# A change to a kernel

A Trainium2 kernel in raw Bass. Each change is traced through the code before it is run; then its result is given, and at the end why.

## The inputs

From the reference program:

~~~python
D_MODEL = 1024
BATCH = 1
SEQ = 1024
DEPTH = 1
GRID_W = 64
CTX_LEN = 256
HY_WIDTH = 512
HY_ORDER = 2
HY_COLS = (HY_ORDER + 1) * HY_WIDTH
S5_WIDTH = 512
S5_GROUP = 16
S5_GROUPS = S5_WIDTH // S5_GROUP
S5_STATE = 64
MIX_WIDTH = HY_WIDTH + S5_WIDTH
IN_COLS = HY_COLS + S5_WIDTH
SHORT_CONV = 3
POS_EMB_DIM = 33
FILTER_WIDTH = 64
FILTER_OUT = HY_ORDER * 2 * HY_WIDTH
DECAY_FAST = 0.3
DECAY_SLOW = 1.5
DECAY_TARGET = 1e-2
N_EXPERTS = 16
EXPERT_FF = 2816
CAPACITY_FACTOR = 2
N_MOD = 6
NORM_EPS = 1e-6
kernel_name = "hybrid_hyena_s5_ec_dit_block"
~~~

The reference program's inputs, by name, type and shape:

~~~text
x: float32 [1, 1024, 1024]
c: float32 [1, 1024]
ctx: float32 [1, 256, 1024]
c_ctx: float32 [1024]
mod_w: float32 [1, 1024, 6144]
mod_b: float32 [1, 6144]
norm1_g: float32 [1, 1024]
norm2_g: float32 [1, 1024]
w_in: float32 [1, 1024, 2048]
w_out: float32 [1, 1024, 1024]
conv_w: float32 [1, 3, 1536]
conv_b: float32 [1, 1536]
hy_w1: float32 [1, 33, 64]
hy_b1: float32 [1, 64]
hy_freq: float32 [1, 2, 64]
hy_w2: float32 [1, 64, 64]
hy_b2: float32 [1, 64]
hy_w3: float32 [1, 64, 2048]
hy_b3: float32 [1, 2048]
hy_bias: float32 [1, 2, 512]
s5_lam_re: float32 [1, 2, 32, 64]
s5_lam_im: float32 [1, 2, 32, 64]
s5_log_step: float32 [1, 2, 32]
s5_b_re: float32 [1, 2, 32, 64, 16]
s5_b_im: float32 [1, 2, 32, 64, 16]
s5_c_re: float32 [1, 2, 32, 16, 64]
s5_c_im: float32 [1, 2, 32, 16, 64]
s5_d: float32 [1, 512]
s5_glu_w: float32 [1, 512, 512]
s5_glu_b: float32 [1, 512]
router_w: float32 [1, 1024, 16]
ex_w_gate: float32 [1, 16, 1024, 2816]
ex_w_up: float32 [1, 16, 1024, 2816]
ex_w_down: float32 [1, 16, 2816, 1024]
final_g: float32 [1024]
~~~

## The kernel

This version passes the check below. Parts that the changes do not touch are left out, as marked.

~~~python
import math
from contextlib import ExitStack
import concourse.bass as bass
import numpy as np
from concourse import mybir
F32 = mybir.dt.float32
F32R = mybir.dt.float32r
I32 = mybir.dt.int32
U32 = mybir.dt.uint32
ALU = mybir.AluOpType
ACT = mybir.ActivationFunctionType
AX = mybir.AxisListType
P = 128
D = 1024
SEQ = 1024
CTX = 256
TOK = CTX + SEQ
# ... lines 18 to 27 left out
XCH = SEQ // T
EPS = 1e-6
NE, FF, CAP = 16, 2816, 128
HALF = SEQ // 2
FEATS, FW = 33, 64
ROUND = 12582912.0
TURN = 6.2831845
INV_TURN = 1.0 / (2.0 * math.pi)
NEXP = 2 * (T + 1)
LAGS = (2 * T - 1) * NH
ROWS = {"c": (0, 8), "c_ctx": (8, 8), "norm1": (16, 8), "conv": (24, 36), "conv_b": (60, 12),
# ... lines 39 to 45 stand in the diff
        return m.reshape(4, P, -1).transpose(1, 0, 2)
    def blocks(mats):
        a = np.stack([tiles(m) for m in mats], 1)
# ... lines 49 to 61 stand in the diff
    fr = np.linspace(1e-4, bands - 1, bands)
    out["feats_t"] = np.concatenate([tt[None], np.cos(np.outer(fr, omega)), -np.sin(np.outer(fr, omega))]).astype(np.float32)
    deltas = np.abs(np.linspace(math.log(1e-2) / 0.3, math.log(1e-2) / 1.5, HY))
    out["decay"] = np.ascontiguousarray(np.exp(-np.outer(tt, deltas)).reshape(8, P, HY).transpose(1, 0, 2)).astype(np.float32)
    steps = np.concatenate([np.arange(T + 1), np.arange(T, -1, -1), np.arange(CH)])
    out["steps"] = np.tile(steps.astype(np.float32), (P, 1))
    out["identity"] = np.eye(P, dtype=np.float32)
# ... lines 69 to 78 left out
class Core:
    def __init__(self, nc, ctx, ins, consts, out):
# ... lines 81 to 83 left out
        self.ps = ctx.enter_context(nc.psum_tensor("psum", [P, 8, 512], F32))
        a = self.arena
        kb = 256
        def at(first, n, start=0):
            return a[:, int((start + first) * kb):int((start + first) * kb) + int(n * kb)]
        self.at = at
# ... lines 90 to 93 left out
        self.spec = at(88, 32).rearrange("p (a f c) -> p a f c", a=4, f=4)
        self.ring = at(120, 32).rearrange("p (s n) -> p s n", s=4)
# ... lines 96 to 118 left out
        self.spec_d = dram("scratch_spec", 2, 4, P, 2048)
        self.mod_d = dram("scratch_mod", 4, D)
        self.x1_d, self.x2_d = dram("scratch_x1", P, 8, HY), dram("scratch_x2", P, HQ, SEQ)
        self.z_u = nc.dram_tensor("scratch_u", (S5W, T, CH), F32).ap()
        self.z_y = nc.dram_tensor("scratch_y", (S5W, T, XCH), F32).ap()
        self.h2 = nc.dram_tensor("scratch_h2", (SEQ, D), F32).ap()
        self.moe = nc.dram_tensor("scratch_moe", (SEQ, D), F32).ap()
        self.stage_sems = []
    def over(self, name, first, n, dtype=F32R):
        return self.nc.alloc_sbuf_tensor_at(name, [P, n * 256], dtype, offset=self.base + first * 1024)[:, :]
# ... lines 129 to 136 left out
def prepare(k):
    nc, ps = k.nc, k.ps
    NC = 2 * PAIRS
    QA = 4
    NU, NSLOT = 24, 3
# ... lines 142 to 148 stand in the diff
    half = k.at(64, 4).rearrange("p (w c) -> p w c", w=2)
    fb = k.at(68, 8).rearrange("p (b w c) -> p b w c", b=2, w=2)
    ab = [k.at(at, 4).rearrange("p (w c) -> p w c", w=2) for at in (76, 140)]
    hid2 = k.at(80, 4)
    w3 = k.at(84, 8)
# ... lines 154 to 185 left out
    used, ev, tr, rowput, kload, kmm, kf, absd, summed, asum, accd, amm, afree, sdr, own, pown, hybin = (
        k.sem("a_" + n) for n in ("used", "ev", "tr", "rowput", "kload", "kmm", "kf", "abs", "summed", "asum", "acc", "amm", "afree", "sd", "own", "pown", "hyb"))
    aready, adone, cn, otd, epd, bdd, str_, lmm, sev, put_in, put_out, put_lw = (
        k.sem("s_" + n) for n in ("aready", "adone", "cneg", "ot", "ep", "bd", "tr", "lmm", "ev", "put_in", "put_out", "put_lw"))
    dmm, cp, done = (k.sem("d_" + n) for n in ("mm", "cp", "done"))
    wgot = [k.sem(f"a_w{s}") for s in range(NSLOT)]
    biasin = [k.sem(f"a_bias{s}") for s in range(2)]
    dgot = [k.sem(f"d_got{s}") for s in range(2)]
    sput = [k.sem(f"d_put{s}") for s in range(2)]
    row_banks = (6, 0)
    def table(eng, link, out, q, d, cre, cim, first, sign, s0, s1):
# ... lines 197 to 199 left out
        pr, pi = bcast(pre[:, cols, e], shape), bcast(pim[:, cols, e], shape)
# ... lines 201 to 204 left out
        eng.tensor_tensor(o[1], cr, pi, ALU.mult)
        eng.tensor_tensor(m0, ci, pi, ALU.mult)
        link(eng.tensor_tensor(m1, ci, pr, ALU.mult))
        eng.tensor_tensor(o[0], o[0], m0, ALU.subtract)
# ... lines 209 to 211 left out
    with nc.Block() as block:
        @block.sync
        def _(sp):
# ... lines 215 to 217 left out
            def unit(u):
                c4, kk = divmod(u, 8)
                if u >= NSLOT:
                    sp.wait_ge(used, u - NSLOT + 1)
                sp.dma_start(wbuf[:, u % NSLOT], wmod[:, kk, c4 * 2 * D:(c4 + 1) * 2 * D]).then_inc(wgot[u % NSLOT], 16)
# ... lines 223 to 227 left out
                for g in range(4):
                    n = c4 * 2 * D + g * 512
                    sp.dma_start(mod_rows[32 * g:32 * g + 1, c4 % 2, :], k.i["mod_b"][0:1, n:n + 512]).then_inc(biasin[c4 % 2], 16)
            def row_out(c4):
                sp.wait_ge(ev, c4 + 1)
# ... lines 233 to 245 stand in the diff
            rows_of("c", k.i["c"].rearrange("b (k p) -> (b k) p", p=P))
            rows_of("c_ctx", k.i["c_ctx"].rearrange("(k p) -> k p", p=P))
            rows_of("norm1", k.i["norm1_g"].rearrange("b (k p) -> (b k) p", p=P))
            rows_of("conv", k.i["conv_w"].rearrange("l w (k p) -> (l w k) p", p=P))
# ... lines 250 to 258 left out
            unit(0)
# ... lines 260 to 266 left out
            unit(1)
            unit(2)
            for u in range(3, 7):
                unit(u)
            dft(0)
            dft(1)
            bias(1)
            for u in range(7, 11):
                unit(u)
            hyb(0)
# ... lines 277 to 300 stand in the diff
        @block.gpsimd
        def _(pool):
            nc.gpsimd.memset(k.ones, 1.0).then_inc(ready, 1)
            pool.wait_ge(ready, 1)
# ... lines 305 to 329 left out
        def _(pe):
            def unit(u):
                c4, kk = divmod(u, 8)
                pe.wait_ge(wgot[u % NSLOT], 16 * (u // NSLOT + 1))
                if kk == 0 and c4:
                    pe.wait_ge(ev, c4)
                for g in range(4):
                    last = nc.tensor.matmul(ps[32 * g:32 * g + 32, 4, :], silu_c[:, kk, :], wbuf[:, u % NSLOT, g * 512:(g + 1) * 512], start=kk == 0, stop=kk == KD - 1)
                last.then_inc(used, 1)
# ... lines 339 to 346 left out
            def row_sums(order, j):
                pe.wait_ge(absd, 8 * order + j + 1)
                if order and j == 0:
                    pe.wait_ge(accd, 1)
                for w in range(2):
                    g = 2 * (j % 2) + w
                    last = nc.tensor.matmul(ps[32 * g:32 * g + 32, 5, :], k.ones[:, 0:32], ab[j % 2][:, w, :], start=j < 2, stop=j >= 6)
                last.then_inc(summed, 1)
            def column_sums(order):
                pe.wait_ge(accd, order + 1)
                pe.wait_ge(kf, 8 * order + 8)
                last = nc.tensor.matmul(ps[:, 6, :], sel, acc, start=True, stop=True)
                if order:
# ... lines 360 to 383 stand in the diff
                for i in range(4):
                    r, d = divmod(i, 2)
                    if i >= 2 or q:
                        pe.wait_ge(sev, 5 * q + max(i - 1, 0))
                    for a in range(QA):
                        last = nc.tensor.transpose(ps[:, 6 + i % 2, a * P:(a + 1) * P], ep[:, r, d, a, :], k.ident)
                    last.then_inc(str_, 1)
                pe.wait_ge(otd, q + 1)
                pe.wait_ge(bdd, q + 1)
                pe.wait_ge(sev, 5 * q + 3)
                o = [ps[32 * a:32 * a + 32, 6, 0:LAGS] for a in range(QA)]
                lhs = lambda r, d, a: bd[:, r, d * QA + a].rearrange("p w h -> p (w h)")
                for r in range(2):
                    for a in range(QA):
                        nc.tensor.matmul(o[a][:, 0:112], lhs(r, 1, a), ot[:, r, 1, a, NH:P], start=r == 0, stop=r == 1)
                for i, (r, d) in enumerate(((0, 0), (1, 0), (0, 1), (1, 1))):
                    for a in range(QA):
                        c = (ct[:, 0], cneg)[r]
                        nc.tensor.matmul(o[a][:, 112:128], lhs(r, d, a), c[:, d * PAIRS + QA * q + a, :], start=i == 0, stop=i == 3)
                for r in range(2):
                    for a in range(QA):
                        last = nc.tensor.matmul(o[a][:, 128:240], lhs(r, 0, a), ot[:, r, 0, a, 0:112], start=r == 0, stop=r == 1)
                last.then_inc(lmm, 1)
# ... lines 407 to 414 left out
            unit(0)
# ... lines 416 to 430 left out
            unit(1)
            pe.wait_ge(sine, 2)
            pe.wait_ge(kload, 48)
            for j in range(8):
# ... lines 435 to 437 left out
                if j:
                    row_sums(0, j - 1)
                unit(2 + j)
            pe.wait_ge(brawd, 1)
            pe.wait_ge(ev, 1)
            for b in range(4):
                last = nc.tensor.transpose(ps[:, 3, b * P:(b + 1) * P], mod_rows[:, 0, b * P:(b + 1) * P], k.ident)
# ... lines 445 to 464 stand in the diff
                if j:
                    row_sums(1, j - 1)
# ... lines 467 to 481 stand in the diff
            act.dma_start(feats, k.c["feats_t"]).then_inc(hload, 16)
            for i, src in enumerate((k.i["hy_b1"], k.i["hy_b2"], k.i["hy_freq"][0, 0:1], k.i["hy_freq"][0, 1:2])):
                act.dma_start(vec[:, i:i + 1], src.rearrange("l n -> n l")).then_inc(hload, 16)
            act.dma_start(w2, k.i["hy_w2"][0]).then_inc(hload, 16)
# ... lines 486 to 491 left out
            def absolute(order, j):
                n = 8 * order + j
                act.wait_ge(kf, n + 1)
                if n >= 2:
                    act.wait_ge(summed, n - 1)
                nc.scalar.activation(ab[j % 2], fb[:, j % 2], ACT.Abs).then_inc(absd, 1)
# ... lines 498 to 509 stand in the diff
                    act.wait_ge(str_, 4 * q + i + 1)
                    if q and i == 0:
                        act.wait_ge(put_in, 16 * q)
                    nc.scalar.activation(et[:, r, d], ps[:, 6 + i % 2, :].rearrange("p (a n) -> p a n", a=QA), ACT.Copy).then_inc(sev, 1)
                act.wait_ge(sev, 5 * q + 4)
                act.dma_start(k.s5_in[q], et.rearrange("p r d a n -> p (r d a n)")).then_inc(put_in, 16)
                act.wait_ge(lmm, q + 1)
                if q:
                    act.wait_ge(put_lw, 16 * q)
                nc.scalar.activation(lw, ps[:, 6, 0:LAGS], ACT.Copy).then_inc(sev, 1)
                act.wait_ge(sev, 5 * q + 5)
                act.dma_start(k.s5_local[QA * q:QA * q + QA].rearrange("a w n -> (a w) n"), lw).then_inc(put_lw, 16)
# ... lines 522 to 524 left out
            nc.scalar.activation(k.at(178.5, 4), ps[:, 2:4, :].rearrange("p b n -> p (b n)"), ACT.Copy).then_inc(brawd, 1)
            act.wait_ge(aready, 1)
            nc.scalar.activation(dt, lt[:, 64:96], ACT.Exp).then_inc(adone, 1)
            for j in range(8):
# ... lines 529 to 531 left out
                    nc.scalar.activation(sc[0], sc[0], ACT.Exp).then_inc(adone, 1)
                if j == 4:
                    act.wait_ge(aready, 3)
                    nc.scalar.activation(sc[1], sc[1], ACT.Sin, scale=TURN)
                    nc.scalar.activation(sc[2], sc[2], ACT.Sin, scale=TURN).then_inc(adone, 1)
# ... lines 537 to 556 stand in the diff
        def _(dve):
            link = Links(dve, own)
            def hidden(layer):
                dve.wait_ge(hmm, layer + 1)
                z = ps[0:FW, 6:8, :].rearrange("p b n -> p (b n)")
                link(ts(hid0, z, vec[:, layer:layer + 1], vec[:, 4 + layer:5 + layer], ALU.add, ALU.mult))
                link(ts(hid1, hid0, ROUND, ROUND, ALU.add, ALU.subtract))
                tt(hid1, hid0, hid1, ALU.subtract).then_inc(hready, 1)
            def kernel_rows(order, j):
# ... lines 566 to 575 left out
                tt(sd[:, 0, j, :], fw, bw, ALU.add)
                tt(sd[:, 1, j, :], bw, fw, ALU.subtract).then_inc(kf, 1)
            def add_bias_tap(order):
# ... lines 579 to 583 left out
                tt(sd[0:1, 0, 0, :], sd[0:1, 0, 0, :], t, ALU.add).then_inc(sdr, 1)
                if order == 0:
                    nc.vector.reciprocal(k.inv_row, ps[:, 6, :]).then_inc(afree, 1)
                else:
                    nc.vector.reciprocal(k.inv_col, ps[:, 7, 0:HQ]).then_inc(afree, 1)
            def mod_row(c4):
                dve.wait_ge(used, 8 * c4 + 8)
# ... lines 591 to 607 stand in the diff
                table(nc.vector, link, ep, q, d, bbar[:, 0], bbar[:, 1], (T + 2, 0), 1, t3, t4)
                if d:
                    nc.vector.tensor_copy(t3[:, 0:1], t4[:, 0:1]).then_inc(epd, 1)
            def diagonals(q):
                if q:
# ... lines 613 to 630 left out
            def steps1():
                for s in (sc[1], sc[2]):
                    link(ts(pre, s, ROUND, ROUND, ALU.add, ALU.subtract))
                    link(tt(s, s, pre, ALU.subtract))
                ts(w0, tau, float(T), None, ALU.mult).then_inc(aready, 1)
                dve.wait_ge(aready, 3)
                link(ts(w1s, w0, ROUND, ROUND, ALU.add, ALU.subtract))
                tt(k.tau8, w0, w1s, ALU.subtract)
# ... lines 639 to 644 left out
            def factors():
# ... lines 646 to 653 left out
                link(tt(q1, q1, w1s, ALU.subtract))
# ... lines 655 to 660 left out
            def scaled_inputs():
# ... lines 662 to 667 left out
                tt(bbar[:, 0], bbar[:, 0], sb[0], ALU.subtract)
# ... lines 669 to 700 left out
                kernel_rows(0, j)
                if j == 1:
                    dve.wait_ge(ctd, 1)
                if j in extras:
                    extras[j]()
# ... lines 706 to 745 stand in the diff
    NQ, A = 8, 2
    C, G = 2 * A, 2 * A
    chunks = [12, 13, 14, 15, 4, 5, 6, 7, 8, 9, 10, 11, 0, 1, 2, 3]
    NCT = len(chunks)
    units = [(n, s) for s in (2, 0, 1) for n in range(3)] + [(3, s) for s in (2, 0, 1)] + [(n, s) for n in range(4, NCT) for s in range(2)]
# ... lines 751 to 764 left out
    x_high, x_low = (k.over(f"p_x{n}", 48 + 32 * i, 32).rearrange("p (k t) -> p k t", k=KD) for i, n in enumerate(("high", "low")))
    c_high, c_low = (k.over(f"p_c{n}", 112 + 8 * i, 8).rearrange("p (k t) -> p k t", k=KD) for i, n in enumerate(("high", "low")))
# ... lines 767 to 802 left out
    with nc.Block() as block:
        @block.sync
        def _(sp):
# ... lines 806 to 891 left out
            sp.dma_start(k.ring[:, 0, :], k.c["dft_signal"][0].rearrange("p m k n -> p (m k n)")).then_inc(pre, 16)
# ... lines 893 to 899 left out
        def _(pe):
# ... lines 901 to 907 left out
            def product(i):
# ... lines 909 to 915 left out
                high, low = (c_high, c_low) if s == 2 else (x_high, x_low)
                for kk in range(KD):
                    nc.tensor.matmul(o, whigh[n % NW][:, kk], high[:, kk, t], start=kk == 0, stop=False)
                    nc.tensor.matmul(o, whigh[n % NW][:, kk], low[:, kk, t], start=False, stop=False)
# ... lines 920 to 930 left out
            def states(q):
# ... lines 932 to 937 left out
                for c in range(C):
                    d, a = divmod(c, A)
# ... lines 940 to 991 left out
        def _(act):
# ... lines 993 to 1001 left out
            def scaled(n):
# ... lines 1003 to 1005 left out
                nc.scalar.activation(xn[:, n % 2, :], xin[:, n % NX, :], ACT.Copy, scale=k.rstd[:, n:n + 1]).then_inc(norm, 1)
            def high_tile(n):
                act.wait_ge(ev, n + 1)
                high = c_high if n < 2 else x_high
                nc.scalar.activation(high[:, :, columns_of(n)], h[:, n % 2], ACT.Copy).then_inc(hhi, 1)
            def high_part(n):
# ... lines 1012 to 1014 left out
                nc.scalar.activation(whigh[n % NW], wraw[n % NW], ACT.Copy).then_inc(whi, 1)
            def middle(i):
# ... lines 1017 to 1024 left out
                elif 11 <= n < 15:
                    act.wait_ge(x2o[n - 11], 16)
                elif n == 15:
# ... lines 1028 to 1030 left out
            def keep(m):
# ... lines 1032 to 1036 left out
                nc.scalar.activation(k.v[:, 4 * r:4 * r + 4, q * P:(q + 1) * P], ps[:, turn_bank(m), :].rearrange("p (j c) -> p j c", j=4), ACT.Copy).then_inc(vev, 1)
            def sines(q):
                cos, sin = cs[q % 4]
                act.wait_ge(angs, q + 1)
                nc.scalar.activation(sin, sin, ACT.Sin, scale=TURN).then_inc(sins, 1)
                act.wait_ge(angc, q + 1)
                nc.scalar.activation(cos, cos, ACT.Sin, scale=TURN).then_inc(sins, 1)
            def states(q):
# ... lines 1045 to 1049 left out
                for c in range(C):
                    act.wait_ge(smm, q * C + c + 1)
                    nc.scalar.activation(bre[:, c, :], ps[:, 4 + c % 2, 0:CH], ACT.Copy)
                    nc.scalar.activation(bim[:, c, :], ps[:, 4 + c % 2, CH:2 * CH], ACT.Copy).then_inc(sev, 1)
            def outputs(q):
# ... lines 1055 to 1057 left out
                nc.scalar.activation(ys[q % 2].rearrange("p (a w) j -> p w a j", w=2), ps[:, 6:8, 0:A * P].rearrange("p w (a j) -> p w a j", a=A), ACT.Copy).then_inc(oev, 1)
# ... lines 1059 to 1091 left out
            sines(0)
            for i in range(7, len(units)):
# ... lines 1094 to 1097 left out
                if i == 8:
                    sines(1)
                if i == 9:
                    sines(2)
                if i >= 11 and i - 11 in range(0, 15, 3):
                    sines(3 + (i - 11) // 3)
# ... lines 1104 to 1111 left out
        def _(pool):
            for n in range(NT):
                high, low = (c_high, c_low) if n < 2 else (x_high, x_low)
                t = columns_of(n)
                pool.wait_ge(hhi, n + 1)
                nc.gpsimd.tensor_tensor(low[:, :, t], h[:, n % 2], high[:, :, t].bitcast(F32), ALU.subtract).then_inc(hlo, 1)
        flat = lambda x: x.rearrange("p c j -> p (c j)")
        @block.vector
        def _(dve):
# ... lines 1121 to 1138 left out
            def low_part(n):
                dve.wait_ge(whi, n + 1)
                tt(wlow[n % NW], wraw[n % NW], whigh[n % NW].bitcast(F32), ALU.subtract).then_inc(wlo, 1)
# ... lines 1142 to 1159 left out
            def keep(m):
                q, r = divmod(m, 2)
# ... lines 1162 to 1166 left out
            def unit(i):
                if i < 12:
                    inputs(i)
                else:
                    neighbours(i)
                if i - 1 in ends and ends[i - 1] + NW < NCT:
                    low_part(ends[i - 1] + NW)
                for m in turns.get(i, []):
                    if m < 8:
                        keep(m)
            def angles(q):
                cos, sin = cs[q % 4]
                if q == 3:
                    dve.wait_ge(uout[2], 16)
                for d in range(2):
                    cols = slice(d * PAIRS + A * q, d * PAIRS + A * q + A)
                    link(tt(sin[:, A * d:A * d + A, :], bcast(k.tau8[:, cols], [P, A, CH]), k.steps[:, NEXP:NEXP + CH].unsqueeze(1).to_broadcast([P, A, CH]), ALU.mult))
                link(ts(turn_t, sin, ROUND, ROUND, ALU.add, ALU.subtract))
                link(tt(sin, sin, turn_t, ALU.subtract))
                ts(cos, sin, 0.25, None, ALU.add).then_inc(angs, 1)
                dve.wait_ge(angs, q + 1)
                link(ts(turn_t, cos, ROUND, ROUND, ALU.add, ALU.subtract))
                tt(cos, cos, turn_t, ALU.subtract).then_inc(angc, 1)
# ... lines 1190 to 1195 left out
            def turn_in(q):
                cos, sin = cs[q % 4]
# ... lines 1198 to 1204 left out
                tt(t1, bre, cos, ALU.mult)
                tt(t3, bim, sin, ALU.mult)
                tt(t2, bim, cos, ALU.mult)
                link(tt(t4, bre, sin, ALU.mult))
                tt(t1, t1, t3, ALU.add)
                link(tt(t2, t2, t4, ALU.subtract))
# ... lines 1211 to 1215 left out
            def turn_back(q):
                cos, sin = cs[q % 4]
                (bre, bim), (t1, t2) = bu[q % 2], t12[q % 2]
                tt(t1, bre, cos, ALU.mult)
                tt(t3, bim, sin, ALU.mult)
                tt(t2, bre, sin, ALU.mult)
                link(tt(t4, bim, cos, ALU.mult))
                tt(t1, t1, t3, ALU.subtract)
# ... lines 1224 to 1237 left out
            unit(0)
            unit(1)
            evacuate(4)
            unit(2)
# ... lines 1242 to 1244 left out
            unit(3)
# ... lines 1246 to 1249 left out
            unit(4)
# ... lines 1251 to 1253 left out
            unit(5)
            unit(6)
            unit(7)
            angles(1)
            unit(8)
            factors(0)
            angles(2)
            for q in range(NQ):
                i = 8 + 3 * q
                turn_in(q)
                unit(i + 1)
                scans(q)
                turn_back(q)
                unit(i + 2)
# ... lines 1268 to 1271 left out
                unit(i + 3)
            for i in range(33, len(units)):
                unit(i)
def long_convs(k):
    nc, ps = k.nc, k.ps
    g = k.at(48, 32).rearrange("p (a f c) -> p a f c", a=4, f=4)
    half = k.at(152, 8).rearrange("p (b w c) -> p b w c", b=2, w=2)
# ... lines 1279 to 1281 left out
    ring = [k.sem(f"l_ring{s}") for s in range(4)]
    sgot = [k.sem(f"l_spec{f}") for f in range(4)]
    mm, cp, own, done, inv, fin = (k.sem("l_" + n) for n in ("mm", "cp", "own", "done", "inv", "fin"))
# ... lines 1285 to 1287 left out
    with nc.Block() as block:
        @block.sync
        def _(sp):
            def signal(f):
                sp.dma_start(k.ring[:, f, :], k.c["dft_signal"][f].rearrange("p m k n -> p (m k n)")).then_inc(ring[f], 16)
            def inverse(i):
                sp.dma_start(k.ring[:, i, :], k.c["dft_inverse"][i].rearrange("p k n -> p (k n)")).then_inc(ring[i], 16)
            def spectra(order, f):
                sp.dma_start(k.spec[:, :, f, :], k.spec_d[order, f].rearrange("p (a c) -> p a c", a=4)).then_inc(sgot[f], 16)
# ... lines 1297 to 1302 left out
            for i in range(4):
                sp.wait_ge(mm, i + 1)
                inverse(i)
                if i:
                    sp.wait_ge(done, i)
                    spectra(1, i - 1)
            sp.wait_ge(done, 4)
# ... lines 1310 to 1324 left out
            sp.wait_ge(done, 8)
# ... lines 1326 to 1330 left out
        def _(pe):
            def forward(order, f, mats):
                m = k.ring[:, f, :].rearrange("p (m k n) -> p m k n", m=4, k=4)
                for mat in mats:
                    for kk in range(4):
                        last = nc.tensor.matmul(ps[:, bank(order, f) + mat, :], m[:, mat, kk, :], k.v[:, 4 * (mat % 2) + kk, :], start=kk == 0, stop=kk == 3)
                return last
            def backward(order, n, kks):
                par, tile = divmod(n, 4)
                for cs in range(2):
                    m = k.ring[:, 2 * par + cs, :].rearrange("p (k n) -> p k n", k=4)
# ... lines 1342 to 1346 left out
            for order in range(2):
                loads = 16 * (2 * order)
                for f in range(4):
                    if order or f:
                        pe.wait_ge(ring[f], loads + 16 if f or not order else 32)
                    if f >= 2:
                        pe.wait_ge(done, 4 * order + f - 1)
# ... lines 1354 to 1360 left out
                pe.wait_ge(done, 4 * order + 3)
                pe.wait_ge(ring[0], loads + 16)
                pe.wait_ge(ring[1], loads + 32)
                for n in range(4):
                    backward(order, n, (0, 1, 2))
                pe.wait_ge(done, 4 * order + 4)
                for n in range(4):
                    par, tile = divmod(n, 4)
                    for cs in range(2):
                        m = k.ring[:, cs, :].rearrange("p (k n) -> p k n", k=4)
# ... lines 1371 to 1374 left out
                pe.wait_ge(ring[2], loads + 32)
                pe.wait_ge(ring[3], loads + 32)
# ... lines 1377 to 1380 left out
        def _(act):
            for order in range(2):
                for f in range(4):
                    i = 4 * order + f
                    act.wait_ge(mm, i + 1)
                    if i >= 2:
                        act.wait_ge(done, i - 1)
                    b = bank(order, f)
                    nc.scalar.activation(half[:, f % 2, 0, :], ps[:, b + 1, :], ACT.Copy)
                    nc.scalar.activation(half[:, f % 2, 1, :], ps[:, b + 3, :], ACT.Copy).then_inc(cp, 1)
# ... lines 1391 to 1395 left out
            for kk in (3, 0, 1):
                nc.scalar.activation(k.w_high[kk], k.wo[:, kk, :], ACT.Copy).then_inc(whi, 1)
            for q in range(4):
                act.wait_ge(fin, 13 + q)
                nc.scalar.activation(k.x_high[q], k.x2t[:, q, :], ACT.Copy).then_inc(xhi, 1)
        @block.vector
        def _(dve):
            link = Links(dve, own)
            tt = nc.vector.tensor_tensor
            def combine(order, f):
                i = 4 * order + f
                dve.wait_ge(cp, i + 1)
                dve.wait_ge(sgot[f], 16 * order + 16)
                b = bank(order, f)
                co, so = half[:, f % 2, 0, :], half[:, f % 2, 1, :]
                re, um, reb, umb = (u[:, i, :] for i in range(4))
                tt(re, ps[:, b, :], co, ALU.add)
                tt(umb, ps[:, b, :], co, ALU.subtract)
                tt(um, ps[:, b + 2, :], so, ALU.add)
                link(tt(reb, ps[:, b + 2, :], so, ALU.subtract))
                for bar, (a, m) in enumerate(((re, um), (reb, umb))):
                    kre, kim = k.spec[:, 2 * bar, f, :], k.spec[:, 2 * bar + 1, f, :]
                    t0, t1, t2, t3 = (u[:, 4 + i, :] for i in range(4))
                    tt(t0, a, kre, ALU.mult)
                    tt(t1, m, kim, ALU.mult)
                    tt(t2, m, kre, ALU.mult)
                    link(tt(t3, a, kim, ALU.mult))
                    tt(a, t0, t1, ALU.add)
                    link(tt(m, t2, t3, ALU.subtract))
                if order == 1 and f == 0:
                    dve.wait_ge(inv, 8)
                tt(g[:, 0, f, :], re, umb, ALU.add)
                tt(g[:, 1, f, :], um, reb, ALU.add)
                tt(g[:, 2, f, :], re, umb, ALU.subtract)
                tt(g[:, 3, f, :], um, reb, ALU.subtract).then_inc(done, 1)
                dve.wait_ge(done, i + 1)
            def gated(n):
                par, tile = divmod(n, 4)
# ... lines 1434 to 1436 left out
            def low_weights(i, kk):
                dve.wait_ge(whi, i + 1)
                tt(k.w_low[kk], k.wo[:, kk, :], k.w_high[kk].bitcast(F32), ALU.subtract).then_inc(wlo, 1)
            def low_rows(q):
                dve.wait_ge(xhi, q + 1)
                tt(k.x_low[q], k.x2t[:, q, :], k.x_high[q].bitcast(F32), ALU.subtract).then_inc(xlo, 1)
            for f in range(4):
                combine(0, f)
# ... lines 1445 to 1448 left out
            for f in range(4):
                combine(1, f)
# ... lines 1451 to 1468 left out
def output_and_route(k):
    nc, ps = k.nc, k.ps
# ... lines 1471 to 1476 left out
    y_high, y_low = ([k.over(f"g_y{n}{q}", at + 4 * q, 4) for q in range(4)] for n, at in (("high", 16), ("low", 56)))
# ... lines 1478 to 1494 left out
    with nc.Block() as block:
# ... lines 1496 to 1516 left out
        def _(act):
            nc.scalar.activation(w_high[2], wo[:, 2, :], ACT.Copy).then_inc(whi, 1)
            r = ROWS["glu_b"][0]
            for n in range(8):
                q, h = divmod(n, 2)
# ... lines 1522 to 1525 left out
            for q in range(4):
                act.wait_ge(fin, 2 * q + 2)
                nc.scalar.activation(y_high[q], y5[:, q, :], ACT.Copy).then_inc(yhi, 1)
                nc.scalar.activation(w_high[4 + q], wo[:, 4 + q, :], ACT.Copy).then_inc(whi, 1)
            def squares(n):
                m, h = divmod(n, 2)
# ... lines 1532 to 1540 left out
            def turned(m):
# ... lines 1542 to 1544 left out
                nc.scalar.activation(h2t, ps[:, 0:2, :].rearrange("p b n -> p (b n)"), ACT.Copy).then_inc(tev, 1)
# ... lines 1546 to 1555 left out
        def _(pool):
            for i, kk in enumerate((2, 4, 5, 6, 7)):
                pool.wait_ge(whi, i + 1)
                nc.gpsimd.tensor_tensor(w_low[kk], wo[:, kk, :], w_high[kk].bitcast(F32), ALU.subtract).then_inc(wlo, 1)
        @block.tensor
        def _(pe):
            def products(n, tiles):
                m, h = divmod(n, 2)
# ... lines 1564 to 1585 left out
            for n in range(8):
                q, h = divmod(n, 2)
# ... lines 1588 to 1618 left out
        def _(dve):
            link = Links(dve, own)
            for n in range(8):
                q, h = divmod(n, 2)
# ... lines 1623 to 1626 left out
            for q in range(4):
                dve.wait_ge(yhi, q + 1)
                nc.vector.tensor_tensor(y_low[q], y5[:, q, :], y_high[q].bitcast(F32), ALU.subtract).then_inc(ylo, 1)
            dve.wait_ge(xg, 32)
            def residual(n):
                m, h = divmod(n, 2)
# ... lines 1633 to 1666 left out
            nc.vector.tensor_tensor(lg, z, bcast(mx, [P, 8, NE]), ALU.subtract).then_inc(ex, 1)
# ... lines 1668 to 1685 left out
            nc.vector.tensor_scalar(ib, both[:, 3, 1], float(HALF), None, ALU.add)
# ... lines 1687 to 1690 left out
            link(nc.vector.tensor_tensor(ia, ia, ib, ALU.subtract))
# ... lines 1692 to 1694 left out
class Weights:
# ... lines 1696 to 1699 left out
    NS, NHI = 6, 3
# ... lines 1701 to 1723 left out
def experts(k):
    nc, ps = k.nc, k.ps
# ... lines 1726 to 1729 left out
    low = [k.over(f"w_low{s}", 16 * s, 16) for s in range(NS)]
# ... lines 1731 to 1742 left out
    used, hi_done, lo_done, idxr, gat, xtr, xev, silu, amul, atr, ahi, alo, yev, put, spared = (
        k.sem("e_" + n) for n in ("used", "high", "low", "idx", "gather", "xtr", "xev", "silu", "amul", "atr", "ahi", "alo", "yev", "put", "spared"))
# ... lines 1745 to 1753 left out
    with nc.Block() as block:
# ... lines 1755 to 1791 left out
        def _(pe):
# ... lines 1793 to 1807 left out
            def products(e, last_e):
                pe.wait_ge(xev, e + 1)
                for n in range(UNITS):
                    pe.wait_ge(lo_done, e * UNITS + n + 1)
                    h, l = high[n % NHI], low[n % NS]
# ... lines 1813 to 1826 left out
                    else:
# ... lines 1828 to 1831 left out
                        for i in range(tiles[d]):
                            f = 4 * d + i
                            a = slice(f * P, (f + 1) * P)
                            for x, m, first in ((at_h, h, True), (at_h, l, False), (at_l, h, False)):
                                for half in range(2):
                                    last = nc.tensor.matmul(ps[:, 6 + half, :], x[:, a], m[:, i * D + half * 512:i * D + (half + 1) * 512],
# ... lines 1838 to 1848 left out
        def _(act):
            def high_part(e, n):
# ... lines 1851 to 1853 left out
                nc.scalar.activation(high[n % NHI][:, 0:w], raw[n % NS][:, 0:w], ACT.Copy).then_inc(hi_done, 1)
            def high_tokens(e):
                act.wait_ge(xtr, e + 1)
                nc.scalar.activation(xt_h, ps[:, 4:6, :].rearrange("p b n -> p (b n)"), ACT.Copy).then_inc(xhi, 1)
            def step(e, last_e):
                for n in range(UNITS):
                    if n + 2 < UNITS:
                        high_part(e, n + 2)
                    elif not last_e:
                        high_part(e + 1, n + 2 - UNITS)
                    if n % 4 == 2 and n < DOWN:
                        c, w = n // 4, chunks[n // 4][1]
                        act.wait_ge(used, multiplied(e, n - 1))
                        if c:
                            act.wait_ge(amul, e * NCW + c)
                        nc.scalar.activation(sg[:, 0:w], two(0, w), ACT.Silu).then_inc(silu, 1)
                    if n % 4 == 1 and 5 <= n <= DOWN + 1:
                        c = n // 4 - 1
                        act.wait_ge(atr, e * NCW + c + 1)
                        nc.scalar.activation(at_h[:, at_cols(c)], two(4, chunks[c][1]), ACT.Copy).then_inc(ahi, 1)
                    if n == XT_AT + 1 and not last_e:
                        high_tokens(e + 1)
# ... lines 1876 to 1878 left out
            experts_of(act, step)
        @block.vector
        def _(dve):
            def low_part(e, n):
                dve.wait_ge(hi_done, e * UNITS + n + 1)
                w = elements(n)
                nc.vector.tensor_tensor(low[n % NS][:, 0:w], raw[n % NS][:, 0:w], high[n % NHI][:, 0:w].bitcast(F32), ALU.subtract).then_inc(lo_done, 1)
            def low_tokens(e):
                dve.wait_ge(xhi, e + 1)
                nc.vector.tensor_tensor(xt_l, ps[:, 4:6, :].rearrange("p b n -> p (b n)"), xt_f, ALU.subtract).then_inc(xev, 1)
            def step(e, last_e):
                for n in range(UNITS):
                    if n + 1 < UNITS:
                        low_part(e, n + 1)
                    elif not last_e:
                        low_part(e + 1, 0)
                    if n and n % 4 == 0 and n <= DOWN:
                        c, w = n // 4 - 1, chunks[n // 4 - 1][1]
                        dve.wait_ge(silu, e * NCW + c + 1)
                        dve.wait_ge(used, multiplied(e, n - 1))
                        if c:
                            dve.wait_ge(atr, e * NCW + c)
                        nc.vector.tensor_tensor(act_[:, 0:w], sg[:, 0:w], two(2, w), ALU.mult).then_inc(amul, 1)
                    if n % 4 == 1 and 5 <= n <= DOWN + 1:
                        c = n // 4 - 1
                        dve.wait_ge(ahi, e * NCW + c + 1)
                        nc.vector.tensor_tensor(at_l[:, at_cols(c)], two(4, chunks[c][1]), at_f[:, at_cols(c)], ALU.subtract).then_inc(alo, 1)
                    if n == XT_AT + 1 and not last_e:
                        low_tokens(e + 1)
                dve.wait_ge(used, multiplied(e, UNITS - 1))
                dve.wait_ge(idxr, 2 * e + 1)
                nc.vector.scalar_tensor_tensor(ye, ps[:, 6:8, :].rearrange("p b n -> p (b n)"), k.gate_t[:, which(e)], k.bc[:, k.G2, :], ALU.mult, ALU.mult).then_inc(yev, 1)
# ... lines 1911 to 1913 left out
            experts_of(dve, step)
# ... lines 1915 to 1950 left out
def build(nc, ins, consts, out, until=99):
    with ExitStack() as ctx:
# ... lines 1953 to 1957 left out
        k.x_high, k.x_low = ([k.over(f"g_x{n}{q}", at + 4 * q, 4) for q in range(4)] for n, at in (("high", 112), ("low", 32)))
# ... lines 1959 to 1969 left out
def kernel(**inputs):
# ... lines 1971 to 1976 left out
    for name in _INS:
        a = _np.ascontiguousarray(inputs[name])
        arrays[f"in_{name}"] = a
        ins[name] = nc.dram_tensor(f"in_{name}", a.shape, _mybir.dt.from_np(a.dtype), kind="ExternalInput").ap()
    for name, a in shape_constants().items():
        arrays[f"const_{name}"] = a
        consts[name] = nc.dram_tensor(f"const_{name}", a.shape, _mybir.dt.from_np(a.dtype), kind="ExternalInput").ap()
    out = nc.dram_tensor("out", (1, SEQ, D), _mybir.dt.float32, kind="ExternalOutput").ap()
# ... lines 1985 to 1987 left out
~~~

## The check

Each version is built for the chip and then run in the instruction-level simulator with its race detector on. The run must end, and the outputs must be finite and agree with the reference within bounds. A version can fail by a data race, a semaphore race, a deadlock, NaN or inf, wrong values, a read of memory that it has not written, or a refusal by the build. The simulator fills memory that was never written with NaN and refuses most reads of bytes that still belong to an earlier tile. The race detector takes semaphore waits and drains, with what follows from them, as order. Queue order serves between TensorE's matmuls and transposes, except in the row-tile case below; on another engine it does not order a compute instruction's write after an earlier compute instruction's read, whatever the distance. It also counts as data races, when nothing orders them, two engines on one PSUM bank and 32-partition quadrant, reads included; two matmuls from different row tiles of one tiling mode into one bank and quadrant; and two Pool instructions in which different Q7 cores both read or both write the same 16 partitions, the cores being counted from each operand's start partition. A wait on an engine's compute instruction covers its earlier compute instructions. Most reads of SBUF or PSUM bytes last written under another tensor's name are refused, padding included.

## Change 1, to the kernel above

~~~diff
--- before.py
+++ after.py
@@ -39,7 +39,8 @@
         "d": (72, 4), "glu_b": (76, 4), "mod_b": (80, 16)}
 NROWS = 96
 def shape_constants():
-    f = np.arange(HALF, dtype=np.float64)
+    low = np.arange(HALF // 2, dtype=np.float64)
+    f = np.concatenate([low, HALF - 1 - low])
     tp = np.arange(HALF, dtype=np.float64)
     out = {}
     def tiles(m):
@@ -49,13 +50,16 @@
         return np.ascontiguousarray(a.reshape(P, 4, 4, 4, P).transpose(3, 0, 1, 2, 4)).astype(np.float32)
     def ang(shift):
         return [2 * np.pi * np.outer(2 * tp + par + shift, f + 0.5) / (2 * SEQ) for par in range(2)]
-    even, odd = ang(0.0)
-    out["dft_filter"] = blocks([np.cos(even), np.cos(odd), np.sin(even), np.sin(odd)])
+    quarter = [2 * np.pi * np.outer(4 * low + r, low + 0.5) / (2 * SEQ) for r in range(4)]
+    cos, sin = ([fn(a) for a in quarter] for fn in (np.cos, np.sin))
+    mats = np.stack([sin[0], sin[2], sin[1], sin[3], cos[1], -cos[3], cos[0], cos[2], cos[1], cos[3], sin[1], -sin[3]])
+    mats = mats.reshape(2, 6, 2, P, 2, P).transpose(4, 0, 3, 1, 2, 5)
+    out["dft_filter"] = np.ascontiguousarray(mats.reshape(4, P, 6, 2, P)).astype(np.float32)
     even, odd = ang(0.5)
     out["dft_signal"] = blocks([np.cos(even), np.cos(odd), np.sin(even), np.sin(odd)])
     inv = [fn(a).T / SEQ for a in (even, odd) for fn in (np.cos, np.sin)]
     out["dft_inverse"] = np.ascontiguousarray(np.stack([tiles(m) for m in inv])).astype(np.float32)
-    t = np.concatenate([np.arange(0, SEQ, 2), np.arange(1, SEQ, 2)])
+    t = np.concatenate([np.arange(r, SEQ, 4) for r in range(4)])
     tt = np.linspace(0.0, 1.0, SEQ, dtype=np.float32)[t].astype(np.float64)
     bands = (FEATS - 1) // 2
     omega = 2.0 * np.pi * t / SEQ
@@ -142,7 +146,8 @@
     tt, ts, stt = nc.vector.tensor_tensor, nc.vector.tensor_scalar, nc.vector.scalar_tensor_tensor
     sd = k.greg.rearrange("p (w j c) -> p w j c", w=2, j=8)
     ring = k.at(32, 16).rearrange("p (s n) -> p s n", s=2)
-    spec = k.at(48, 16).rearrange("p (s a c) -> p s a c", s=2, a=4)
+    spec = [k.at(48, 16).rearrange("p (s a c) -> p s a c", s=2, a=4)] * 3 + [k.at(84, 16).rearrange("p (s a c) -> p s a c", s=2, a=4)]
+    even_p, even_m = ([k.at(at, 2) for at in ats] for ats in ((72, 76), (74, 78)))
     raw = k.at(48, 8)
     hid0, hid1 = (k.at(56 + 4 * i, 4)[0:FW, :] for i in range(2))
     feats = k.at(64, 4)[0:FEATS, :]
@@ -233,13 +238,15 @@
                 for g in range(4):
                     r, h = divmod(4 * (c4 - 1) + g, 2)
                     sp.dma_start(k.mod_d[r:r + 1, h * 512:h * 512 + 512], mod_rows[32 * g:32 * g + 1, c4 % 2, :]).then_inc(rowput, 16)
-            def dft(g):
-                if g >= 2:
-                    sp.wait_ge(dmm, 2 * (g - 2) + 2)
-                sp.dma_start(ring[:, g % 2, :], k.c["dft_filter"][g % 4].rearrange("p m k n -> p (m k n)")).then_inc(dgot[g % 2], 16)
-            def spec_out(g):
-                sp.wait_ge(done, 2 * g + 2)
-                sp.dma_start(k.spec_d[g // 4, g % 4], spec[:, g % 2].rearrange("p a c -> p (a c)")).then_inc(sput[g % 2], 16)
+            def dft(h):
+                if h >= 2:
+                    sp.wait_ge(dmm, 3 * (h - 2) + 3)
+                sp.dma_start(ring[:, h % 2, 0:1536], k.c["dft_filter"][h % 4].rearrange("p m k n -> p (m k n)")).then_inc(dgot[h % 2], 16)
+            def spec_out(i):
+                order, g = divmod(i, 2)
+                sp.wait_ge(done, 6 * i + 6)
+                for s in (1, 0):
+                    sp.dma_start(k.spec_d[order, 2 * s + g], spec[i][:, s].rearrange("p a c -> p (a c)")).then_inc(sput[s], 16)
             def hyb(order):
                 sp.wait_ge(absd, 8 * order + 7)
                 sp.dma_start(fb[0:1, 0, 0, :], k.i["hy_bias"][0, order:order + 1, :]).then_inc(hybin, 16)
@@ -277,24 +284,29 @@
             unit(11)
             unit(12)
             bias(2)
-            for g in range(4):
-                unit(13 + 2 * g)
-                if g < 2:
-                    dft(g + 2)
-                spec_out(g)
-                if g < 3:
-                    unit(14 + 2 * g)
+            unit(13)
+            dft(2)
+            unit(14)
+            unit(15)
+            dft(3)
+            unit(16)
+            spec_out(0)
+            unit(17)
+            unit(18)
             row_out(1)
             dft(4)
+            unit(19)
+            unit(20)
             dft(5)
-            for u in range(20, NU):
+            spec_out(1)
+            for u in range(21, NU):
                 unit(u)
             hyb(1)
             row_out(2)
-            for g in range(4, 8):
-                if g + 2 < 8:
-                    dft(g + 2)
-                spec_out(g)
+            dft(6)
+            dft(7)
+            spec_out(2)
+            spec_out(3)
             for s in range(2):
                 sp.wait_ge(sput[s], 64)
             sp.wait_ge(rowput, 128)
@@ -360,24 +372,20 @@
                     for q in range(HQ):
                         last = nc.tensor.matmul(ps[:, 7, q:q + 1], acc[:, q * P:(q + 1) * P], sel[:, 0:1], start=True, stop=True)
                 last.then_inc(amm, 1)
-            def matrix(g, mat):
-                m = ring[:, g % 2, :].rearrange("p (m k n) -> p m k n", m=4, k=4)
-                for kk in range(4):
-                    last = nc.tensor.matmul(ps[:, mat, :], m[:, mat, kk, :], sd[:, mat // 2, 4 * (mat % 2) + kk, :], start=kk == 0, stop=kk == 3)
-                return last
-            def sines(g, between=None):
-                pe.wait_ge(dgot[g % 2], 16 * (g // 2 + 1))
-                if g:
-                    pe.wait_ge(done, 2 * g - 1)
-                matrix(g, 2)
-                if between:
-                    between()
-                matrix(g, 3).then_inc(dmm, 1)
-            def cosines(g):
-                if g:
-                    pe.wait_ge(done, 2 * g)
-                matrix(g, 0)
-                matrix(g, 1).then_inc(dmm, 1)
+            def step(i):
+                h, s = i // 3, i % 6
+                pe.wait_ge(dgot[h % 2], 16 * (h // 2 + 1))
+                if i >= 3:
+                    pe.wait_ge(done, i - 2)
+                m = ring[:, h % 2, 0:1536].rearrange("p (m k n) -> p m k n", m=6, k=2)
+                seq = sd[:, 0 if s >= 3 else 1]
+                for b in range(2):
+                    r = 2 * b + (1 if s % 3 else 0)
+                    o = ps[:, 1 + s % 3 if s % 3 else b, :]
+                    for kk in range(2):
+                        last = nc.tensor.matmul(o, m[:, 2 * (s % 3) + b, kk, :], seq[:, 2 * r + kk, :],
+                                                start=kk == 0 and (b == 0 or s % 3 == 0), stop=kk == 1 and (b == 1 or s % 3 == 0))
+                last.then_inc(dmm, 1)
             def quarter(q):
                 pe.wait_ge(afree, q // 2 + 1)
                 pe.wait_ge(epd, q + 1)
@@ -445,20 +453,22 @@
             last.then_inc(tr, 1)
             pe.wait_ge(kf, 8)
             pe.wait_ge(colsd, 3)
-            sines(0, lambda: row_sums(0, 7))
+            step(0)
+            row_sums(0, 7)
+            unit(10)
+            step(1)
             column_sums(0)
-            unit(10)
+            unit(11)
+            step(2)
             pe.wait_ge(sdr, 1)
-            cosines(0)
-            unit(11)
-            for g in range(1, 4):
-                sines(g)
-                unit(10 + 2 * g)
-                cosines(g)
-                unit(11 + 2 * g)
-                if g % 2:
-                    quarter(g // 2)
-            pe.wait_ge(done, 8)
+            units_at = {3: 12, 4: 13, 6: 14, 7: 15, 9: 16, 10: 17}
+            for i in range(3, 12):
+                step(i)
+                if i in units_at:
+                    unit(units_at[i])
+                if i % 6 == 5:
+                    quarter(i // 6)
+            pe.wait_ge(done, 12)
             pe.wait_ge(sev, 10)
             for j in range(8):
                 kernel_rows(1, j)
@@ -467,15 +477,18 @@
                 if j < 6:
                     unit(18 + j)
             pe.wait_ge(kf, 16)
-            sines(4, lambda: row_sums(1, 7))
+            step(12)
+            row_sums(1, 7)
+            step(13)
             column_sums(1)
+            step(14)
             pe.wait_ge(sdr, 2)
-            cosines(4)
-            for g in range(5, 8):
-                sines(g)
-                cosines(g)
-                if g % 2:
-                    quarter(g // 2)
+            step(15)
+            step(16)
+            quarter(2)
+            for i in range(17, 24):
+                step(i)
+            quarter(3)
         @block.scalar
         def _(act):
             act.dma_start(w1, k.i["hy_w1"][0]).then_inc(hload, 16)
@@ -498,12 +511,11 @@
             def total(order):
                 act.wait_ge(summed, 8 * order + 8)
                 nc.scalar.activation(acc, ps[:, 5, :], ACT.Copy).then_inc(accd, 1)
-            def half_of(g, pos):
-                i, pair = 2 * g + pos, 1 - pos
+            def half_of(i):
                 act.wait_ge(dmm, i + 1)
-                if i >= 2:
-                    act.wait_ge(done, i - 1)
-                nc.scalar.activation(half[:, pair, :], ps[:, 2 * pair + 1, :], ACT.Copy).then_inc(cp, 1)
+                if i >= 6:
+                    act.wait_ge(done, i - 5)
+                nc.scalar.activation(half[:, (i // 3) % 2, :], ps[:, 1, :], ACT.Copy).then_inc(cp, 1)
             def quarter(q):
                 for i in range(4):
                     r, d = divmod(i, 2)
@@ -537,20 +549,22 @@
                 if j == 6:
                     act.wait_ge(used, 8)
                     nc.scalar.activation(mod_rows[:, 0, :], ps[:, 4, :], ACT.Copy).then_inc(ev, 1)
+            half_of(0)
             total(0)
-            for g in range(4):
-                half_of(g, 0)
-                half_of(g, 1)
-                if g % 2:
-                    quarter(g // 2)
+            half_of(3)
+            quarter(0)
+            half_of(6)
+            half_of(9)
+            quarter(1)
             for j in range(8):
                 absolute(1, j)
+            half_of(12)
             total(1)
-            for g in range(4, 8):
-                half_of(g, 0)
-                half_of(g, 1)
-                if g % 2:
-                    quarter(g // 2)
+            half_of(15)
+            quarter(2)
+            half_of(18)
+            half_of(21)
+            quarter(3)
             act.wait_ge(put_in, 64)
             act.wait_ge(put_lw, 64)
         @block.vector
@@ -591,17 +605,33 @@
                 dve.wait_ge(biasin[c4 % 2], 64)
                 r = mod_rows[:, c4 % 2, :]
                 tt(r, ps[:, 4, :], r, ALU.add).then_inc(ev, 1)
-            def combine(g, pos):
-                i, pair = 2 * g + pos, 1 - pos
-                dve.wait_ge(cp, i + 1)
-                if g >= 2:
-                    dve.wait_ge(sput[g % 2], 16 * (g // 2))
-                o, h, b = spec[:, g % 2], half[:, pair, :], ps[:, 2 * pair, :]
-                tt(o[:, pair, :], b, h, ALU.add)
-                if pair == 0:
-                    tt(o[:, 2, :], b, h, ALU.subtract).then_inc(done, 1)
+            def even(i):
+                h = i // 3
+                dve.wait_ge(cp, h + 1)
+                if h % 2:
+                    dve.wait_ge(summed, 8 * (i // 12) + 7)
+                tt(even_p[h % 2], ps[:, 0, :], half[:, h % 2, :], ALU.add)
+                tt(even_m[h % 2], ps[:, 0, :], half[:, h % 2, :], ALU.subtract).then_inc(done, 1)
+                dve.wait_ge(done, i + 1)
+            def odd(i):
+                group, s = i // 6, i % 6
+                dve.wait_ge(dmm, i + 1)
+                o, b = spec[group][:, (s + 2) % 3], ps[:, 1 + s % 3, :]
+                if group in (1, 2) and s < 3:
+                    dve.wait_ge(sput[s - 1], 16 * group)
+                if s == 1:
+                    tt(o[:, 1, :], b, even_p[0], ALU.add)
+                    tt(o[:, 3, :], b, even_p[0], ALU.subtract).then_inc(done, 1)
+                elif s == 2:
+                    tt(o[:, 1, :], b, even_m[0], ALU.subtract)
+                    tt(o[:, 3, :], b, even_m[0], ALU.add).then_inc(done, 1)
+                elif s == 4:
+                    tt(o[:, 0, :], even_p[1], b, ALU.add)
+                    tt(o[:, 2, :], even_p[1], b, ALU.subtract).then_inc(done, 1)
                 else:
-                    tt(o[:, 3, :], h, b, ALU.subtract).then_inc(done, 1)
+                    tt(o[:, 0, :], even_m[1], b, ALU.add)
+                    tt(o[:, 2, :], even_m[1], b, ALU.subtract).then_inc(done, 1)
+                dve.wait_ge(done, i + 1)
             def states_table(q, d):
                 if q:
                     dve.wait_ge(str_, 4 * q)
@@ -706,40 +736,48 @@
             modulation_columns()
             factors()
             scaled_inputs()
+            even(0)
             add_bias_tap(0)
-            combine(0, 0)
+            odd(1)
+            odd(2)
             states_table(0, 0)
+            even(3)
             states_table(0, 1)
-            combine(0, 1)
             diagonals(0)
-            combine(1, 0)
-            combine(1, 1)
+            odd(4)
+            odd(5)
+            even(6)
             states_table(1, 0)
-            combine(2, 0)
+            odd(7)
+            odd(8)
+            mod_row(1)
+            even(9)
             states_table(1, 1)
-            combine(2, 1)
-            mod_row(1)
+            odd(10)
             diagonals(1)
-            combine(3, 0)
-            combine(3, 1)
+            odd(11)
             for j in range(8):
                 kernel_rows(1, j)
             mod_row(2)
             states_table(2, 0)
+            even(12)
             add_bias_tap(1)
-            combine(4, 0)
+            odd(13)
+            odd(14)
             states_table(2, 1)
-            combine(4, 1)
             diagonals(2)
-            combine(5, 0)
-            combine(5, 1)
+            even(15)
+            odd(16)
+            odd(17)
             states_table(3, 0)
-            combine(6, 0)
+            even(18)
+            odd(19)
+            odd(20)
             states_table(3, 1)
-            combine(6, 1)
+            even(21)
+            odd(22)
             diagonals(3)
-            combine(7, 0)
-            combine(7, 1)
+            odd(23)
 def mix(k):
     nc, ps = k.nc, k.ps
     NT, NX, NW, NZ = TOK // P, 5, 3, 3
~~~

### Trace

1. The hunks, in order.
- Constants: `f` becomes low frequencies, then mirrored ones. `dft_filter` becomes [4,P,6,2,P]. `t` is ordered by residue mod 4.
- Buffers: `spec` becomes four views, three on at(48,16) and one on at(84,16). `even_p`/`even_m` lie at 72, 76 / 74, 78.
- Sync: `dft(h)` fills 1536 elements of a ring slot; `spec_out(i)` sends two slots; the issue order is new.
- PE: `step(i)`, 24 of them, on banks 0..3.
- ACT: `half_of` evacuates bank 1 on every third step.
- DVE: `even`/`odd` replace `combine`, with `done` now reaching 24.

2. Does the constant layout match `step`? The stack is (12,256,256). `reshape(2,6,2,P,2,P).transpose(4,0,3,1,2,5)` gives (frequency half, sine/cosine, p, m, kk, n), so block index = 2*fhalf + kind. Step 0 has h=0 (sines, first half); step 3 has h=1 (cosines); step 6 has h=2 (sines, second half); step 12 has h=4, block 0. `m=6, k=2` over 1536 = 6*2*128 fits a slot of 2048. For s=1, matrices 2 and 3 are sin[1] and sin[3], and r=1,3 reads `seq[:, 2*r+kk]` = tiles 2,3,6,7. The new `t` puts residue r in tiles 2r and 2r+1. These agree.

3. Are the signs right? With f'=511-f the angle is πr/2 - θ. Its sine is -sin, cos, sin, -cos for r=0..3; its cosine is cos, sin, -cos, -sin.
- For s=2, bank 3 holds cos1 - cos3 and `even_m` = sin0 - sin2. The even part is -`even_m`, so row 1 = `b - even_m`. Row 3 was odd minus even in the old code (`h - b`), hence `b + even_m`. Both match.
- For s=1, rows 1 and 3 are b ± `even_p`, which matches.
- For s=5, bank 3 holds sin1 - sin3 and even = cos0 - cos2, so rows 0 and 2 are `even_m` ± b, which matches.
- Slot (s+2)%3 is 0 for s=1,4 and 1 for s=2,5. `2 * s + g` stores low tiles 0,1 and mirrored tiles 2,3, the order of `f` in `ang(0.5)` used by signal and inverse alike. The spectrum convention holds.

4. Accumulation flags. Steps with s%3==0 open a separate group in bank 0 and in bank 1, each with start at kk=0. The others run four matmuls into one bank with one start and one stop. No group shares a bank with an open one.

5. Can `step` overwrite an unread bank? Steps i and i-3 share banks, and `pe.wait_ge(done, i - 2)` is met when instruction i-3 is consumed. Step 3 waits done>=1, from `even(0)`. Bank 1 is read by ACT, and `even` waits `cp`, so done covers it too. Step 23 waits done 21. Step 0 touches banks 0,1 early, but `pe.wait_ge(kf, 8)` covers the kernel-row reads; step 12 has kf 16 and done 12. PE, ACT and DVE are then never together on a bank and quadrant, which the Trainium skill's PSUM page names a collision error even for two reads.

6. Are `even_p[0]` and `even_m[0]` (72..76) clear of `fb[:,1]`? Its last ACT reader is `absolute(order,7)`, ahead of `half_of(0)` or `half_of(12)`; cp covers it. DVE's own reads end in kf, which PE awaits before dmm, which ACT awaits before cp. `even_p[1]` and `even_m[1]` (76..80) overlap `ab[0]`: its last PE read is row_sums j=6, the 7th or 15th increment, exactly `8 * (i // 12) + 7`. In order 1, kernel rows and absolutes follow `odd(11)`, which waits its own done. DVE write-to-read gaps are closed by `dve.wait_ge(done, i + 1)`, needed because the skill's VectorE page says the drain does not make such a read safe.

7. `half`: slot (i//3)%2. half_of(6) waits done 1, the read by even(0); half_of(9) waits done 4, the read by even(3). half_of(3) writes a fresh slot. cp reaches h+1 in order.

8. Spec reuse. Group 1 writes slot 0 after sput[0]>=16 and slot 1 after sput[1]>=16; group 2 waits 32. The cosine rows follow in the same slots. spec_out(1) is issued only after done 12, so no earlier increment mixes with these waits; spec_out(2) comes after done 18. Group 3 at 84..100 needs `w3` (84..92) dead: kernel_rows(1,7) precedes step 12 on PE, and odd(19) waits dmm 20. Who owns 92..100 is in left-out lines. The final waits of 64 match four increments per slot.

9. Ring and deadlock, order 0. dft(2) waits dmm 3, all readers of slot 0. Sync reaches it after unit(13), which needs used 11, that is unit 10 after step 0. PE runs step 0, row sums, unit 10, step 1, column sums, unit 11, step 2. Column sums need `total(0)`, after `half_of(0)` (dmm 1) and summed 8; both are earlier. DVE's even(0) needs cp 1, then the tap raises sdr before step 3. The tap alters `sd[:,0]`, and steps 0..2 read `sd[:,1]`. PE quarter(0) needs the tables and diagonals that DVE makes before odd(4), and ACT enters quarter(0) after half_of(3), dmm 4. No cycle.

10. Middle: step 7 needs done 5, step 8 done 6. odd(7) needs spec_out(0), which sync issues after unit(16); that needs used 14, unit 13 after step 4. mod_row(1) needs used 16, unit 15 after step 7, and PE needs ev 2 only at unit 16 after step 9 (done 7). dft(4) needs dmm 9, dft(5) dmm 12, unit(20) used 18. Units 21..23 follow unit 18 onward in the kernel-row loop.

11. Last trips: step 15 needs done 13, step 16 done 14. quarter(2) follows, its tables made before even(15), and ACT has half_of(15) before it. Step 17 then frees odd(17). dft(6) needs dmm 15, dft(7) dmm 18; step 18 awaits dgot[0] 64, the fourth load. DVE's diagonals(3) comes before odd(23), while PE reaches quarter(3) after step 23 (done 21). Everything drains.

12. add_bias_tap now runs while `even_p[0]` and `even_m[0]` are live. Where its `t` lies is left out, so nothing is claimed. The DMA of `hyb` touches only 68..70.

13. Weighing: algebra, banks, buffers and counts all close. The riskiest new access is the `spec[3]` write over 84..100; its printed part is closed by odd(19)'s `dve.wait_ge(dmm, i + 1)` behind the last kernel rows, its upper half rests on unprinted allocations. The forecast is a pass.

Verdict before the run: it passes the check (chance of passing: 77 in 100).

### Result

The version passed the check. It also gave the right result on a Trainium2 chip.

## Why change 1 passed

A near version deadlocked:

~~~text
DeadlockException: Deadlock detected!
simulate(): machine quiescent with 35 timeline(s) still parked — deadlock:
  core 0 I-1069: parked on SemWait { wait: SyncWait { sync_type: semaphore, id: 146, ant_name: Some("s_tr"), wait_mode: sem_ge_imm, wait_value: Some(5), wait_reg: None }, receive_overhead_ns: 4 }
  core 0 I-1405: parked on SemWait { wait: SyncWait { sync_type: semaphore, id: 152, ant_name: Some("d_mm"), wait_mode: sem_ge_imm, wait_value: Some(11), wait_reg: None }, receive_overhead_ns: 7 }
[cut]
~~~

From that version to this one:

~~~diff
--- before.py
+++ after.py
@@ -751,8 +751,8 @@
             odd(7)
             odd(8)
+            mod_row(1)
             even(9)
             states_table(1, 1)
             odd(10)
-            mod_row(1)
             diagonals(1)
             odd(11)
~~~

The easiest place to break is the order of `mod_row(1)` on the Vector queue. After `step(9)`, `units_at` sends PE to `unit(16)`. There `divmod(16, 8)` gives c4 = 2, kk = 0, so PE runs `pe.wait_ge(ev, c4)` with value 2. The second increment of `ev` comes from `mod_row(1)`. That needs `used` at 16, which `unit(15)` supplies after `step(7)`. In the passing order `mod_row(1)` stands after `odd(8)`, whose own wait is `dmm` 9, so everything it needs precedes `unit(16)`.

In the near version `mod_row(1)` stood after `odd(10)`. `odd(10)` waits `dmm` for 11, which only `step(10)` gives, and `step(10)` stands behind `unit(16)` on PE. DVE therefore waits for PE while PE waits for DVE. The message prints I-1405 parked on `d_mm` at 11, which is that DVE wait. I-1069, parked on `s_tr` at 5, fits ACT in `quarter(1)` with `4 * q + i + 1`, a victim because PE's `quarter(1)` follows `step(11)`. PE's own wait on `ev` lies in the cut part, so it is likely.

The rule comes from the code: each engine's program runs in order, and a wait must not stand ahead of the instruction that its partner needs first.

The trace in hindsight. Step 10 decided it: it placed `mod_row(1)` at `used` 16 after `step(7)`, and `ev` 2 at `unit(16)` after `step(9)`. It did not spell out that moving the row behind `odd(10)` would close a cycle. 

Two doubts rested on left-out lines: who owns 92..100 under `spec[3]` in step 8, and where the tap's `t` lies in step 12. The simulator pass shows no race or foreign read there in that run, and the separate chip run gave the right result.

To carry over. When work is re-interleaved across engine queues, check for each first-of-group wait, such as `ev` before `unit(16)`, that its producer stands ahead of any wait in its own queue that needs a later step of the waiting engine.
